# A change to a kernel

A Trainium2 kernel in Tile. Each change is traced through the code before it is run; then its result is given, and at the end why.

## The inputs

From the reference program:

~~~python
D_MODEL = 1024
BATCH = 1
SEQ = 256
DEPTH = 2
GRID_W = 64
CTX_LEN = 256
MIX_WIDTH = D_MODEL
GLA_WIDTH = MIX_WIDTH // 2
GLA_HEADS = 4
GLA_DV = GLA_WIDTH // GLA_HEADS
GLA_DK = GLA_DV // 2
GLA_KDIM = GLA_HEADS * GLA_DK
GLA_GATE_RANK = 16
GLA_GATE_NORM = 16.0
GLA_CHUNK = 64
NA_WIDTH = MIX_WIDTH - GLA_WIDTH
NA_HEADS = 8
NA_DH = NA_WIDTH // NA_HEADS
NA_WIN_H = 8
NA_WIN_W = 16
ROPE_BASE = 10000.0
D_FF = 11 * D_MODEL // 4
N_EXPERTS = 8
TOP_K = 2
D_FF_EXPERT = 7 * D_MODEL // 2
N_DENSE = (DEPTH + 1) // 2
N_MOE = DEPTH // 2
EPS = 1e-6
PROJ_SIZES = (GLA_KDIM, GLA_KDIM, GLA_WIDTH, GLA_WIDTH, 2 * GLA_GATE_RANK, NA_WIDTH, NA_WIDTH, NA_WIDTH)
PROJ_TOTAL = 2 * GLA_KDIM + 2 * GLA_WIDTH + 2 * GLA_GATE_RANK + 3 * NA_WIDTH
kernel_name = "hybrid_gla_natten_moe_dit"
_drawn_inputs = setup_inputs
def setup_inputs(seed: int = 0) -> dict:
    key = jax.random.key(seed)
    ks = jax.random.split(key, 24)
    nrm = lambda k, shape, scale: jax.random.normal(k, shape, jnp.float32) * scale
    D = D_MODEL
    return {
        "x": nrm(ks[0], (BATCH, SEQ, D), 1.0),
        "c": nrm(ks[1], (BATCH, D), 1.0),
        "ctx": nrm(ks[2], (BATCH, CTX_LEN, D), 1.0),
        "c_ctx": nrm(ks[3], (D,), 1.0),
        "w_ada": nrm(ks[4], (DEPTH, D, 6 * D), 0.5 * D ** -0.5),
        "b_ada": nrm(ks[5], (DEPTH, 6 * D), 0.02),
        "g_pre_mix": 1.0 + nrm(ks[6], (DEPTH, D), 0.02),
        "g_post_mix": 1.0 + nrm(ks[7], (DEPTH, D), 0.02),
        "g_pre_ffn": 1.0 + nrm(ks[8], (DEPTH, D), 0.02),
        "g_post_ffn": 1.0 + nrm(ks[9], (DEPTH, D), 0.02),
        "w_in": nrm(ks[10], (DEPTH, D, PROJ_TOTAL), D ** -0.5),
        "gla_w_gate": nrm(ks[11], (DEPTH, 2, GLA_GATE_RANK, GLA_KDIM), GLA_GATE_RANK ** -0.5),
        "gla_b_gate": nrm(ks[12], (DEPTH, 2, GLA_KDIM), 0.1),
        "gla_g_norm": 1.0 + nrm(ks[13], (DEPTH, GLA_DV), 0.02),
        "na_rpb": nrm(ks[14], (DEPTH, NA_HEADS, 2 * NA_WIN_H - 1, 2 * NA_WIN_W - 1), 0.1),
        "w_out": nrm(ks[15], (DEPTH, MIX_WIDTH, D), MIX_WIDTH ** -0.5),
        "ffn_w_gate": nrm(ks[16], (N_DENSE, D, D_FF), D ** -0.5),
        "ffn_w_up": nrm(ks[17], (N_DENSE, D, D_FF), D ** -0.5),
        "ffn_w_down": nrm(ks[18], (N_DENSE, D_FF, D), D_FF ** -0.5),
        "moe_w_router": nrm(ks[19], (N_MOE, D, N_EXPERTS), D ** -0.5),
        "moe_w_gate": nrm(ks[20], (N_MOE, N_EXPERTS, D, D_FF_EXPERT), D ** -0.5),
        "moe_w_up": nrm(ks[21], (N_MOE, N_EXPERTS, D, D_FF_EXPERT), D ** -0.5),
        "moe_w_down": nrm(ks[22], (N_MOE, N_EXPERTS, D_FF_EXPERT, D), D_FF_EXPERT ** -0.5),
    }
def setup_inputs(seed=0):
    import zlib
    import numpy as np
    out = dict(_drawn_inputs(seed))
    spreads = {}
    factors = {'g_post_mix': 2.848, 'na_rpb': 8.0, 'g_pre_ffn': 2.944, 'g_post_ffn': 8.0}
    for name, (base, spread) in spreads.items():
        noise = np.random.default_rng([zlib.crc32(name.encode()), seed]).standard_normal(out[name].shape)
        drawn = base * np.exp(spread * noise) if base else spread * noise
        out[name] = __import__('jax').numpy.asarray(drawn.astype(out[name].dtype))
    for name, factor in factors.items():
        out[name] = (out[name] * factor).astype(out[name].dtype)
    return out
~~~

## The kernel

This version passes the check below. Parts that the changes do not touch are left out, as marked.

~~~python
from contextlib import ExitStack
import numpy as np
import concourse.bass as bass
import concourse.tile as tile
from concourse import mybir
from concourse._compat import with_exitstack
F32 = mybir.dt.float32
F32R = mybir.dt.float32r
I32 = mybir.dt.int32
AF = mybir.ActivationFunctionType
ALU = mybir.AluOpType
AX = mybir.AxisListType
P = 128
D = 1024
KD = D // P
NT = 512
EPS = 1e-6
# ... lines 18 to 23 stand in the diff
    same = (s // 64) == (c // 64)
    groups = {}
    def put(group, name, a):
        g = groups.setdefault(group, ([], {}))
        at = sum(x.shape[1] for x in g[0])
        a = np.asarray(a, np.float32)
        g[1][name] = (at, a.shape[1])
        g[0].append(a)
    put("base", "ident", np.eye(P))
    sel = np.zeros((P, 2))
    sel[i % 32 == 0, 0] = 1.0
    sel[i % 32 == 1, 1] = 1.0
    put("base", "sel", sel)
# ... lines 37 to 48 left out
    cos, sin = np.zeros((P, 256)), np.zeros((P, 256))
    for d in range(P):
        ang = (row if d % 64 < 32 else col) * inv[d % 16]
        cos[d], sin[d] = np.cos(ang), np.sin(ang)
    put("mix", "cos", cos)
    put("mix", "sin", sin)
    for nm, le, ref in (("F", s <= c, 32), ("B", s >= c, 31)):
        r = (c // 64) * 64 + ref
        le_ref = (s <= r) if nm == "F" else (s >= r)
        put("gla", "T" + nm, np.concatenate([(same & le) * 1.0 - (same & le_ref) * 1.0, (same & le) * 1.0], 1) / 16.0)
        put("gla", "R" + nm, (same & ~le) / 16.0)
    cq = i % 64
    lo = np.clip(cq - 8, 0, 48)[:, None]
# ... lines 62 to 75 stand in the diff
    NRAW, NSPL = 5, 3
    def sbuf(**kw):
        return tc.tile_pool(reuse_waits="tile", **kw)
    pers = ctx.enter_context(sbuf(name="pers", bufs=1))
    wp = ctx.enter_context(sbuf(name="wp", bufs=1))
    dp = ctx.enter_context(sbuf(name="dp", bufs=1, space=bass.MemoryType.DRAM))
# ... lines 82 to 85 left out
    def urgent(fn):
# ... lines 87 to 90 left out
    def banks_of(wide, halves=False):
# ... lines 92 to 102 left out
    def ps():
        w, n = bank_pool[-1]
        if n is None:
            return w.tile([P, 1024], F32, tag="psw", name="psw")[:, 0:512]
        return n.tile([P, 512], F32, tag="ps", name="ps")
# ... lines 108 to 111 left out
    def load_consts(pool, group, later=False):
        arr, where = CONSTS[group]
        t = pool.tile([P, arr.shape[1]], F32, name="cst_" + group)
        def load():
            nc.sync.dma_start(t, A["c_" + group])
        if not later:
            load()
        def get(name, lo=0, n=None):
            o, w = where[name]
            return t[:, o + lo:o + (w if n is None else lo + n)]
        return (get, load) if later else get
    def wraw(src, a, pool=wp, bufs=NRAW):
# ... lines 124 to 142 stand in the diff
                return (self.extra, 1) if k % (NSPL + 1) == 0 else (wp, NSPL)
            pool, units = self.spare
            return (pool, len(units)) if k in units else (wp, NSPL)
# ... lines 146 to 152 stand in the diff
                yield from fn(*self.ready[k])
        def run(self):
            for _ in self.gen():
                pass
    def mm3(o, lr, ll, rr, rl, start, stop):
        nc.tensor.matmul(o, lr, rr, start=start, stop=False)
        nc.tensor.matmul(o, lr, rl, start=False, stop=False)
        nc.tensor.matmul(o, ll, rr, start=False, stop=stop)
    def kview(w, u, cols, rows=256):
        return w[u * rows:(u + 1) * rows, cols].rearrange("(k p) c -> p k c", p=P)
    def weave(main, filler, each):
        due = 0.0
        for i, _ in enumerate(main):
# ... lines 166 to 169 left out
        for _ in filler:
# ... lines 171 to 177 left out
        for _ in range(n):
# ... lines 179 to 196 left out
    class Right:
        def __init__(self, name):
            self.held = sbuf(name=name, bufs=1, side="right")
            self.pool = self.held.__enter__()
# ... lines 201 to 214 left out
    nc.vector.tensor_copy(selbc, B_("sel").unsqueeze(2).to_broadcast([P, 2, P]))
    HR = pers.tile([P, KD, NT], F32R, name="HR")
    HL = pers.tile([P, KD, NT], F32R, name="HL")
# ... lines 218 to 222 left out
    silu = pers.tile([P, KD, 2], F32, name="silu")
    nc.scalar.activation(silu, cond, AF.Exp, scale=-1.0)
# ... lines 225 to 231 left out
    def build_rel(l):
        src = A["rpb"]
# ... lines 234 to 238 left out
    def ada_rows(l, j, split=False):
        acc = ps()
        w = A["w_ada"][l]
        for half in range(2):
# ... lines 243 to 248 left out
        rows = ad.pool.tile([P, 512], F32, tag="adarows", bufs=2, name="adarows")
# ... lines 250 to 264 left out
        late = None
# ... lines 266 to 274 left out
    def ada_scale(l, which, k=slice(0, KD)):
        if (l, which) not in scales:
            scales[l, which] = pers.tile([P, KD, 2], F32, name=f"sc{l}{which}")
        sc = scales[l, which]
        base = 24 * which + 8
# ... lines 280 to 284 left out
    def gtb():
        return pers.tile([P, D], F32, tag="gtb", bufs=2, name="gtb")
# ... lines 287 to 314 left out
        nc.scalar.activation(xn, x, AF.Copy, scale=y)
# ... lines 316 to 359 left out
            def fn(wr, wl):
                yield from part(u, wr, wl, 0, NT)
                if u == nb - 1:
                    end()
            return fn
        return [(srcs[u], job(u)) for u in range(nb)]
    def halves_jobs(specs, between, mid=()):
        parts = [proj_T(*sp) for sp in specs]
        held = []
        def job(i, u):
            def fn(wr, wl):
                held.append((i, u, wr, wl))
                yield from parts[i][1](u, wr, wl, 0, 256)
                next(between, None)
                if i == len(parts) - 1 and u == len(parts[i][0]) - 1:
                    yield from between
                    yield from mid
                    for i2, u2, wr2, wl2 in held:
                        yield from parts[i2][1](u2, wr2, wl2, 256, NT)
                        if u2 == len(parts[i2][0]) - 1:
                            parts[i2][2]()
            return fn
        return [(src, job(i, u)) for i, p_ in enumerate(parts) for u, src in enumerate(p_[0])]
    def proj_tok_jobs(w, c0, tts, lhs, nk, after, tail=0):
        banks = {}
        nu = nk // 2
        held = {}
        def mms(u, wr, wl, tt):
            for k2 in range(2):
                kk = 2 * u + k2
                s = slice(k2 * 512, (k2 + 1) * 512)
                lr, ll = lhs(kk, slice(tt * P, (tt + 1) * P))
                mm3(banks[tt], lr, ll, wr[:, s], wl[:, s], kk == 0, kk == nk - 1)
        def job(u):
            def fn(wr, wl):
                if not banks:
                    banks.update({tt: ps() for tt in tts})
                if u < nu - tail:
                    for tt in tts:
                        mms(u, wr, wl, tt)
                        yield
                else:
                    held[u] = (wr, wl)
                if u == nu - 1:
                    for tt in tts:
                        for v in sorted(held):
                            mms(v, *held[v], tt)
                            yield
                        after(tt, banks[tt])
                        yield
            return fn
        return [((kview(w, u, slice(c0, c0 + 512)), 2), job(u)) for u in range(nu)]
    def wide_jobs(w, tts, lhs, nk, after, tail, begin=None, apart=False):
        banks, held = {}, {}
        def mms(kk, wr, wl, tt, parts):
            lr, ll = parts
            t = slice(tt * P, (tt + 1) * P)
            for a_, b_ in ((lr, wr), (lr, wl), (ll, wr)):
                for half in range(2):
                    c = slice(half * 512, (half + 1) * 512)
                    o = banks[tt][half] if apart else banks[tt][:, c]
                    nc.tensor.matmul(o, a_[:, t], b_[:, c], start=kk == 0 and b_ is wr and a_ is lr,
                                     stop=kk == nk - 1 and a_ is ll)
# ... lines 423 to 464 left out
        st = {}
# ... lines 466 to 568 left out
                    nc.tensor.matmul(pe[:, 0:256], W("R" + nm), g[i], start=i == 0, stop=i == 1)
# ... lines 570 to 591 left out
                E = gc.tile([P, 2, 256], F32, tag="E", bufs=2, name="E")
# ... lines 593 to 799 left out
            sums = mx.tile([P, arr.shape[1]], F32R, name="sums")
# ... lines 801 to 805 left out
                raw = wp.tile([P, 1024], F32, tag="raw", bufs=NRAW, name="raw")
# ... lines 807 to 883 left out
    class Out:
        def __init__(self, l):
            self.l = l
            qtts = [0, 1, 2, 3] if l == 0 else [0, 1]
            self.stream = Stream(wide_jobs(A["w_out"][l], qtts, lambda kk: (HR[:, kk, :], HL[:, kk, :]), KD,
                                           lambda *a: self.after(*a), tail=KD, begin=lambda: self.begin(), apart=l == 1))
# ... lines 890 to 895 left out
        def run(self, after, begin=log_tables):
# ... lines 897 to 901 left out
            return [self.pool.tile([P, D], F32, tag="wl", bufs=KD - NSPL, name="hs") for _ in range(2)]
    NF = FF // P
    class Dense:
        def __init__(self, *first):
            wg, wu = A["ffn_w_gate"][0], A["ffn_w_up"][0]
# ... lines 907 to 912 left out
            def both(f0):
                def after(banks):
                    for b in range(2):
                        hid = self.hid[f0 + b]
# ... lines 917 to 922 left out
        def run(self, t4, fill, gt, nxt, wx, early):
            hid, own = self.hid, range(2, 10)
            with sbuf(name="ff", bufs=1) as ff:
                hid += [None if f in own else ff.tile([P, NT], F32, name=f"hid{f}") for f in range(NF)]
                with banks_of(0):
# ... lines 928 to 930 left out
                    for f in own:
                        hid[f] = right.pool.tile([P, NT], F32, name=f"hid{f}")
                    weave(self.body.gen(), fill, 1)
                log_tables()
                with banks_of(4), sbuf(name="fd", bufs=1) as fd:
                    def hid_lhs(f):
# ... lines 937 to 942 left out
                        lo = fd.tile([P, NT], F32R, tag="hidl", bufs=4, name="hidl")
# ... lines 944 to 946 left out
                    Stream(wide_jobs(A["ffn_w_down"][0], [0, 1, 2, 3], hid_lhs, NF, post(t4, gt, nxt), tail=4),
                           spare=(fd, range(18, 20))).run()
    NFB = FFE // 512
    class Router:
        def __init__(self, mo, mg, M, sc, sh):
            self.mo, self.mg, self.M = mo, mg, M
            wro = mo.tile([P, KD, NE], F32, name="wro")
            nc.sync.dma_start(wro, A["w_router"])
            self.wsc = mo.tile([P, KD, 32], F32, name="wsc")
            nc.gpsimd.memset(self.wsc, 0.0)
            nc.vector.tensor_tensor(out=self.wsc[:, :, 0:NE], in0=wro, in1=sc[:, :, 0:1].to_broadcast([P, KD, NE]), op=ALU.mult)
            nc.vector.tensor_tensor(out=wro, in0=wro, in1=sh[:, :, 0:1].to_broadcast([P, KD, NE]), op=ALU.mult)
            wsh = mo.tile([P, NE], F32, name="wsh")
# ... lines 960 to 973 stand in the diff
            self.ss = self.mo.tile([P, 1], F32, tag="n_ss", bufs=2, name="n_ss")
            nc.scalar.activation(junk, xs[tt], AF.Square, accum_out=self.ss)
        def norm_y(self, tt):
            self.y.append(rstd_of(self.mo, self.ss, 1, 1.0 / D))
        def rows_hi(self, pool, tt):
            r = pool.tile([P, D], F32R, name=f"xr{tt}")
            lo = pool.tile([P, D], F32R, name=f"xl{tt}")
            nc.scalar.activation(r, xs[tt], AF.Copy, scale=self.y[tt])
            self.x.append((r, lo))
        def rows_lo(self, tt, c=slice(0, D)):
            r, lo = self.x[tt]
            nc.vector.scalar_tensor_tensor(out=lo[:, c], in0=xs[tt][:, c], scalar=self.y[tt], in1=r.bitcast(F32)[:, c],
                                           op0=ALU.mult, op1=ALU.subtract)
        def turn(self, tt):
            self.pts = []
            for half in range(2):
                pt = ps()
                for d in range(4):
                    k = 4 * half + d
                    nc.tensor.transpose(pt[:, d * P:(d + 1) * P], xs[tt][:, k * P:(k + 1) * P], ident)
                self.pts.append(pt)
        def turned(self, on_act=()):
            for half, pt in enumerate(self.pts):
                o, pv = self.xT[:, 4 * half:4 * half + 4, :], pt.rearrange("p (k t) -> p k t", k=4)
# ... lines 998 to 1016 left out
        def best(self, tt):
            mo, pt = self.mo, self.pt
            lg = mo.tile([P, NE], F32, name=f"lg{tt}")
            nc.vector.scalar_tensor_tensor(out=lg, in0=pt[:, 0:NE], scalar=self.y[tt], in1=self.cst, op0=ALU.mult, op1=ALU.add)
            m = mo.tile([P, 8], F32, name=f"m{tt}")
            ix = mo.tile([P, 8], mybir.dt.uint32, name=f"ix{tt}")
            nc.vector.max(m, lg)
            nc.vector.max_index(ix, m, lg)
            self.m_ix = m, ix
        def choose(self, tt):
            mo, (m, ix) = self.mo, self.m_ix
            eq = mo.tile([P, 2, NE], F32, name=f"eq{tt}")
# ... lines 1029 to 1053 stand in the diff
                w1 = mo.tile([P, 1], F32, name=f"w1{tt}")
# ... lines 1055 to 1092 stand in the diff
                             start=start, stop=stop, skip_group_check=True)
        def picked(self, pg, p, d):
            at = self.region(2 * p).start
            o = (slice(None), d, slice(at, at + 256))
            sc, sh = self.sc[:, d, 0:1], self.sh[:, d, 0:1]
# ... lines 1098 to 1105 stand in the diff
                for tt in range(2):
                    o = (2 * i + tt) * P
                    nc.tensor.transpose(pt[:, o:o + P], self.G[tt][:, i, :].bitcast(F32), ident)
            gt = self.ml.tile([P, 2, 256], F32R, tag="GT", bufs=2, name="GT")
            nc.scalar.activation(gt.rearrange("p a t -> p (a t)"), pt, AF.Copy)
            self.GT[2 * p], self.GT[2 * p + 1] = gt[:, 0, :], gt[:, 1, :]
        def acc(self, d):
            return self.acc8[d // 4 * 2 + d % 2][:, (d // 2 % 2) * 256:(d // 2 % 2 + 1) * 256]
        def first(self, tt, ds, part):
            if tt == 0 and part == 0:
                for i in (0, 1):
                    self.acc8[ds[0] // 2 + i] = ps_half()
            for d in ds:
                self.pick(self.acc(d), d, tt, part, tt == 0 and part == 0 and d % 4 < 2, tt == 1 and part == 1)
        def first_picked(self, places):
            at = self.region(0).start
            hs = [t.rearrange("p (d t) -> p d t", d=4)[:, 2 * j:2 * j + 2, :] for t in places for j in range(2)]
            def mod(q):
                for d in (2 * q, 2 * q + 1):
                    sc, sh = self.sc[:, d, 0:1], self.sh[:, d, 0:1]
# ... lines 1126 to 1151 left out
        def jobs(self):
            out = []
            for e in range(NE):
                js = self.expert(e)
                for i, (src, fn) in enumerate(js):
                    out.append((src, self.with_side(fn, e, i)))
# ... lines 1158 to 1168 stand in the diff
                if e % 2 == 1 and e + 1 < NE:
                    if i == GATHER_UNIT:
                        self.filler = self.gather(e // 2 + 1)
# ... lines 1172 to 1195 stand in the diff
                hid = st.pop((fb, "hid"))
                pt = ps()
# ... lines 1198 to 1203 stand in the diff
                    log_tables()
                nc.vector.tensor_tensor(out=tl, in0=pt, in1=tr.bitcast(F32), op=ALU.subtract)
                st[fb, "t"] = (tr, tl)
            def dn(fb, j):
                def fn(wr, wl):
                    if fb == 0 and j == 0:
                        st["y"] = [ps(), ps()]
                    tr, tl = st[fb, "t"]
# ... lines 1212 to 1240 stand in the diff
            for half in range(2):
                c = slice(half * 512, (half + 1) * 512)
# ... lines 1243 to 1260 stand in the diff
            else:
                self.late = late
    def moe(gt_mix, gt_out, out_w):
        sc, sh = scsh[-1]
        acc = xs[2:4]
        ad.close()
        rm = Right("rm")
        with sbuf(name="mo", bufs=1) as mo:
# ... lines 1269 to 1277 stand in the diff
                    nc.scalar.preload_act_table_set("natural_log_exp_and_others")
                    st.load(first)
                    st.prime(1)
                def side():
                    for _ in range(3):
                        yield
                    R.turn(0)
                    R.turned((1,))
                    R.norm_y(0)
                    st.prime(3)
# ... lines 1288 to 1301 left out
                def post1(tt, bank):
# ... lines 1303 to 1334 left out
                    E.one_hot(0, (1,))
                    R.rows_lo(1, slice(0, 512))
                    R.rows_lo(1, slice(512, D))
                    for h in range(2):
                        for part in range(2):
                            for q in (2 * h, 2 * h + 1):
                                E.first(1, (2 * q, 2 * q + 1), part)
                    E.first_picked(out_w.places())
                    st.prime(4)
                with banks_of(2, halves=True):
                    with order:
                        out_w.run(post1, begin)
# ... lines 1347 to 1354 stand in the diff
                        E.ml = held.enter_context(sbuf(name="ml", bufs=1))
                    E.make_room = make_room
                    with held, tc.manual_schedule():
                        by_hand.append(1)
                        st.run()
                        by_hand.clear()
            with banks_of(0), sbuf(name="fin", bufs=1) as fin:
                rm.close()
                u = [fin.tile([P, D], F32, name=f"f_u{tt}") for tt in range(2)]
                ss = [fin.tile([P, 1], F32, name=f"f_ss{tt}") for tt in range(2)]
                def squares():
                    for tt in range(2):
                        nc.scalar.activation(HL[:, 2 * tt:2 * tt + 2, :].rearrange("p a t -> p (a t)"), acc[tt], AF.Square,
                                             accum_out=ss[tt])
# ... lines 1369 to 1384 stand in the diff
                    squares()
                with tc.manual_schedule():
                    y = [rstd_of(mo, ss[0], 1, 1.0 / D)]
                    for tt in range(2):
                        for half in range(2):
                            if tt == 0 and half == 1:
                                y.append(rstd_of(mo, ss[1], 1, 1.0 / D))
                            c = slice(half * 512, (half + 1) * 512)
                            nc.vector.scalar_tensor_tensor(out=xs[tt][:, c], in0=u[tt][:, c], scalar=y[tt], in1=xs[tt][:, c],
                                                           op0=ALU.mult, op1=ALU.add)
                            nc.sync.dma_start(out[tt * P:(tt + 1) * P, c], xs[tt][:, c])
    class Next:
        def __init__(self, sc_sh, in_place=False):
            self.sc_sh, self.held, self.in_place = sc_sh, [], in_place
# ... lines 1399 to 1402 left out
        def turn(self, pool, h=None):
            if h is None:
                t = pool.tile([P, KD, P], F32, tag="t4", name="n_h")
                h = [t[:, 0:4, :], t[:, 4:8, :]]
            norm_T(h, *self.held.pop(0), *self.sc_sh)
        def late(self, pool, halves=None):
# ... lines 1409 to 1413 left out
    def start(sp, xT, srcs, part, end):
        raws, acc, ss = {}, {}, []
# ... lines 1416 to 1418 left out
                raws[q, u] = raw = (sp if u % 2 else wp).tile([P, 1024], F32, tag="raw", bufs=4 if u % 2 else NRAW, name="raw")
# ... lines 1420 to 1422 left out
        def ada_mm(q, u):
            if u == 0:
                acc[q] = ps()
            for k2 in range(2):
                kk = 2 * u + k2
# ... lines 1428 to 1430 left out
        def ada_copy(q):
            acc[q, 0] = ad.pool.tile([P, 512], F32, tag="adarows", bufs=2, name="adarows")
            nc.scalar.activation(acc[q, 0], acc[q], AF.Copy)
        def ada_turn(q):
            pc = ps()
# ... lines 1436 to 1449 left out
        def turn(tt):
            for d4 in range(2):
                pt = ps()
                for e in range(4):
                    nc.tensor.transpose(pt[:, e * P:(e + 1) * P], xs[tt][:, (4 * d4 + e) * P:(4 * d4 + e + 1) * P], ident)
                o, i_ = xT[d4][:, :, tt * P:(tt + 1) * P], pt.rearrange("p (d t) -> p d t", d=4)
                if d4:
                    nc.scalar.activation(o, i_, AF.Copy)
                else:
                    nc.vector.tensor_copy(o, i_)
        def modulate(q):
            sc, sh = ada_scale(0, 0, slice(2 * q, 2 * q + 2))
# ... lines 1462 to 1473 left out
            wr = wp.tile([P, 1024], F32R, tag="wr", bufs=NSPL, name="wr")
            wl = wp.tile([P, 1024], F32R, tag="wl", bufs=NSPL, name="wl")
# ... lines 1476 to 1534 left out
        nx = Next(Lazy())
# ... lines 1536 to 1542 left out
        nx = Next(Lazy(), in_place=True)
# ... lines 1544 to 1609 left out
~~~

## The check

Each version is built for the chip and then run in the instruction-level simulator with its race detector on. The run must end, and the outputs must be finite and agree with the reference within bounds. A version can fail by a data race, a semaphore race, a deadlock, NaN or inf, wrong values, a read of memory that it has not written, or a refusal by the build. The simulator fills memory that was never written with NaN and refuses most reads of bytes that still belong to an earlier tile. Tile gives a tile its slot at its first write; tiles of one tag take their slots in the order in which the code first writes them, while other ready work may be reordered; a deadlock over slots is found when the kernel is built. The race detector takes semaphore waits and drains, with what follows from them, as order. Queue order serves between TensorE's matmuls and transposes, except in the row-tile case below; on another engine it does not order a compute instruction's write after an earlier compute instruction's read, whatever the distance. It also counts as data races, when nothing orders them, two engines on one PSUM bank and 32-partition quadrant, reads included; two matmuls from different row tiles of one tiling mode into one bank and quadrant; and two Pool instructions in which different Q7 cores both read or both write the same 16 partitions, the cores being counted from each operand's start partition. A wait on an engine's compute instruction covers its earlier compute instructions. Most reads of SBUF or PSUM bytes last written under another tensor's name are refused, padding included.

## Change 1, to the kernel above

~~~diff
--- before.py
+++ after.py
@@ -18,6 +18,9 @@
 FF = 2816
 FFE = 3584
 NE = 8
+FIXED = 2
+RANKS = 3, 0, 4, 1, 5, 2
+HALF = 64
 def make_consts():
     i = np.arange(P)
     s, c = i[:, None], i[None, :]
@@ -62,14 +65,16 @@
     ck = np.arange(64)[None, :]
     put("mix", "namask", np.where((ck >= lo) & (ck < lo + 16), 0.0, -1e30))
     put("moe", "tri", s < c)
-    put("moe", "ones", np.ones((P, P)))
     put("moe", "iota", np.repeat(i[None, :], P, 0))
     put("moe", "fold", (s % 32) == np.arange(NE)[None, :])
+    put("moe", "want", np.repeat(np.array([RANKS]), P, 0))
     return {k: (np.ascontiguousarray(np.concatenate(g[0], 1)), g[1]) for k, g in groups.items()}
 CONSTS = make_consts()
 AHEAD = 3
 ROOM_UNIT, GATHER_UNIT = 72, 32
-HID_UNIT, LAST_HID_UNIT = 2, -3
+POOL_COLS = 256
+HID_UNIT, IDS_UNIT = 2, 16
+RING = 5
 @with_exitstack
 def kernel_body(ctx: ExitStack, tc: tile.TileContext, A: dict, out: bass.AP):
     nc = tc.nc
@@ -124,19 +129,24 @@
         raw = pool.tile([P, 1024], F32, tag="raw", bufs=bufs, name="raw") if bufs else pool
         nc.sync.dma_start(raw.rearrange("p (a b) -> p a b", a=a), src)
         return raw
-    def wunit(raw, pool, bufs):
+    def wunit(raw, pool, bufs, shared=0):
         wr = pool.tile([P, 1024], F32R, tag="wr", bufs=bufs, name="wr")
         wl = pool.tile([P, 1024], F32R, tag="wl", bufs=bufs, name="wl")
         nc.scalar.activation(wr, raw, AF.Copy)
-        nc.vector.tensor_tensor(out=wl, in0=raw, in1=wr.bitcast(F32), op=ALU.subtract)
+        n = 1024 - shared
+        nc.vector.tensor_tensor(out=wl[:, 0:n], in0=raw[:, 0:n], in1=wr.bitcast(F32)[:, 0:n], op=ALU.subtract)
+        if shared:
+            nc.gpsimd.tensor_tensor(out=wl[:, n:1024], in0=raw[:, n:1024], in1=wr.bitcast(F32)[:, n:1024], op=ALU.subtract)
         return wr, wl
     class Stream:
         def __init__(self, jobs, ahead=1, spare=(None, ()), extra=None):
             self.jobs, self.raw, self.ready, self.ahead, self.spare, self.extra = jobs, {}, {}, ahead, spare, extra
             self.ring = [(wp, NRAW)]
+            self.shared = lambda k: 0
         def load(self, n):
             for k in range(len(self.raw), min(n, len(self.jobs))):
-                self.raw[k] = wraw(*self.jobs[k][0], *self.ring[0])
+                src, a = self.jobs[k][0]
+                self.raw[k] = wraw(src() if callable(src) else src, a, *self.ring[0])
                 self.ring.append(self.ring.pop(0))
         def split_at(self, k):
             if self.extra:
@@ -146,7 +156,7 @@
         def prime(self, n):
             self.load(n)
             for k in range(len(self.ready), min(n, len(self.jobs))):
-                self.ready[k] = wunit(self.raw[k], *self.split_at(k))
+                self.ready[k] = wunit(self.raw[k], *self.split_at(k), self.shared(k))
         def gen(self):
             for k, (_, fn) in enumerate(self.jobs):
                 self.prime(k + 1 + self.ahead)
@@ -960,14 +970,19 @@
             nc.vector.tensor_reduce(out=wsh, in_=wro.rearrange("p k e -> p e k"), axis=AX.X, op=ALU.add)
             self.wsh = wsh
             self.ones = mo.tile([P, P], F32R, name="onesr")
-            nc.vector.tensor_copy(self.ones, M("ones"))
+            nc.vector.tensor_scalar(out=self.ones, in0=M("iota"), scalar1=0.0, scalar2=1.0, op0=ALU.mult, op1=ALU.add)
             self.tri = mo.tile([P, P], F32R, name="trir")
             nc.vector.tensor_copy(self.tri, M("tri"))
-            self.y, self.x, self.tops, self.sel, self.pos, self.wsel = [], [], [], [], [], []
+            self.y, self.x, self.tops = [], [], []
+            self.Q = mo.tile([P, 7, NE], F32, name="Q")
+            self.pos, self.sel, self.wsel = ([self.Q[:, 2 * i + tt, :] for tt in range(2)] for i in range(3))
+            nc.gpsimd.tensor_copy(self.Q[:, 6, :], M("iota", 0, NE))
+            self.base = mo.tile([P, NE], F32, name="base")
+            nc.gpsimd.memset(self.base, float(P))
             self.xT = xs[3].rearrange("p (k t) -> p k t", k=KD)
         def shift_part(self):
             pc = ps()
-            nc.tensor.matmul(pc[:, 0:NE], self.M("ones"), self.wsh, start=True, stop=True)
+            nc.tensor.matmul(pc[:, 0:NE], self.ones.bitcast(F32), self.wsh, start=True, stop=True)
             self.cst = self.mo.tile([P, NE], F32, name="cst")
             nc.vector.tensor_copy(self.cst, pc[:, 0:NE])
         def norm_sq(self, tt, junk):
@@ -1029,25 +1044,21 @@
             nc.vector.tensor_tensor(out=eq, in0=self.M("iota", 0, NE).unsqueeze(1).to_broadcast([P, 2, NE]),
                                     in1=ix[:, 0:2].unsqueeze(2).to_broadcast([P, 2, NE]), op=ALU.is_equal)
             oh1 = eq[:, 0, :]
-            s = mo.tile([P, NE], F32R, name=f"sel{tt}")
-            nc.vector.tensor_tensor(out=s, in0=oh1, in1=eq[:, 1, :], op=ALU.add)
-            self.sel.append(s)
+            nc.vector.tensor_tensor(out=self.sel[tt].bitcast(F32R), in0=oh1, in1=eq[:, 1, :], op=ALU.add)
             self.tops.append((m, oh1))
         def place_sum(self, tt):
             self.pp = ps()
             if tt == 1:
-                nc.tensor.matmul(self.pp[:, 0:NE], self.ones, self.sel[0], start=True, stop=False)
-            nc.tensor.matmul(self.pp[:, 0:NE], self.tri, self.sel[tt], start=tt == 0, stop=True)
+                nc.tensor.matmul(self.pp[:, 0:NE], self.ones, self.sel[0].bitcast(F32R), start=True, stop=False)
+            nc.tensor.matmul(self.pp[:, 0:NE], self.tri, self.sel[tt].bitcast(F32R), start=tt == 0, stop=True)
         def place(self, tt):
-            po = self.mo.tile([P, NE], F32, name=f"pos{tt}")
-            nc.vector.tensor_copy(po, self.pp[:, 0:NE])
-            self.pos.append(po)
+            nc.vector.tensor_copy(self.pos[tt], self.pp[:, 0:NE])
         def weights(self):
             mo = self.mo
             for tt, (m, oh1) in enumerate(self.tops):
                 oh2 = mo.tile([P, NE], F32, name=f"oh2{tt}")
                 pin = keep_order
-                pin(nc.vector.tensor_tensor(out=oh2, in0=self.sel[tt].bitcast(F32), in1=oh1, op=ALU.subtract))
+                pin(nc.vector.tensor_tensor(out=oh2, in0=self.sel[tt], in1=oh1, op=ALU.subtract))
                 w2 = mo.tile([P, 1], F32, name=f"w2{tt}")
                 pin(nc.vector.tensor_tensor(out=w2, in0=m[:, 1:2], in1=m[:, 0:1], op=ALU.subtract))
                 nc.scalar.activation(w2, w2, AF.Exp)
@@ -1055,38 +1066,72 @@
                 nc.vector.tensor_scalar(out=w1, in0=w2, scalar1=1.0, scalar2=None, op0=ALU.add)
                 nc.vector.reciprocal(out=w1, in_=w1)
                 nc.vector.tensor_tensor(out=w2, in0=w2, in1=w1, op=ALU.mult)
-                ws = mo.tile([P, NE], F32, name=f"wsel{tt}")
+                ws = self.wsel[tt]
                 nc.vector.tensor_scalar(out=ws, in0=oh2, scalar1=w2, scalar2=None, op0=ALU.mult)
                 nc.vector.scalar_tensor_tensor(out=ws, in0=oh1, scalar=w1, in1=ws, op0=ALU.mult, op1=ALU.add)
-                self.wsel.append(ws)
             pc = ps()
             for tt in range(2):
-                nc.tensor.matmul(pc[:, 0:NE], self.ones, self.sel[tt], start=tt == 0, stop=tt == 1)
+                nc.tensor.matmul(pc[:, 0:NE], self.ones, self.sel[tt].bitcast(F32R), start=tt == 0, stop=tt == 1)
+            self.count = mo.tile([P, NE], F32, name="count")
+            nc.vector.tensor_copy(self.count, pc[:, 0:NE])
+        def rank(self, pool):
+            mo, n = self.mo, NE - FIXED
+            key = mo.tile([P, NE], F32, name="key")
+            nc.vector.scalar_tensor_tensor(out=key, in0=self.count, scalar=float(NE), in1=self.Q[:, 6, :], op0=ALU.mult, op1=ALU.subtract)
+            key = key[:, FIXED:NE]
+            def scratch():
+                return pool.tile([P, 256], F32, tag="hg", bufs=2, name="hg")
+            at = scratch()[:, 0:n * n].rearrange("p (a b) -> p a b", a=n)
+            nc.vector.tensor_tensor(out=at, in0=key.unsqueeze(1).to_broadcast([P, n, n]),
+                                    in1=key.unsqueeze(2).to_broadcast([P, n, n]), op=ALU.is_gt)
+            rank = mo.tile([P, n], F32, name="rank")
+            nc.vector.tensor_reduce(out=rank, in_=at, axis=AX.X, op=ALU.add)
+            nc.vector.tensor_tensor(out=at, in0=rank.unsqueeze(1).to_broadcast([P, n, n]),
+                                    in1=self.M("want").unsqueeze(2).to_broadcast([P, n, n]), op=ALU.is_equal)
+            self.T = mo.tile([P, 7, NE], F32, name="T")
+            t = scratch()[:, 0:7 * n * n].rearrange("p (q a b) -> p q a b", q=7, a=n)
+            nc.vector.tensor_tensor(out=t, in0=self.Q[:, :, FIXED:NE].unsqueeze(2).to_broadcast([P, 7, n, n]),
+                                    in1=at.unsqueeze(1).to_broadcast([P, 7, n, n]), op=ALU.mult)
+            nc.vector.tensor_reduce(out=self.T[:, :, FIXED:NE], in_=t, axis=AX.X, op=ALU.add)
+            self.ids = mo.tile([P, n], I32, name="ids")
+            nc.vector.tensor_copy(self.ids, self.T[:, 6, FIXED:NE])
+            b = self.base[:, FIXED:NE]
+            nc.vector.tensor_scalar(out=b, in0=rank, scalar1=2.5, scalar2=-float(P - HALF), op0=ALU.is_gt, op1=ALU.mult)
+            nc.vector.tensor_scalar(out=b, in0=b, scalar1=float(P), scalar2=None, op0=ALU.add)
+            over = mo.tile([P, NE], F32, name="over")
+            nc.vector.tensor_tensor(out=over, in0=self.count, in1=self.base, op=ALU.subtract)
             cm = mo.tile([P, 1], F32, name="cm")
-            nc.vector.tensor_reduce(out=cm, in_=pc[:, 0:NE], axis=AX.X, op=ALU.max)
+            nc.vector.tensor_reduce(out=cm, in_=over, axis=AX.X, op=ALU.max)
+            nc.vector.tensor_scalar(out=cm, in0=cm, scalar1=512.0, scalar2=None, op0=ALU.add)
             self.most = mo.tile([P, 1], I32, name="most")
             nc.vector.tensor_copy(self.most, cm)
+        def table(self, p, tt):
+            t = self.Q if p < FIXED else self.T
+            return [t[:, 2 * i + tt, p:p + 1] for i in range(3)]
     class Experts:
-        def __init__(self, R, base, sc, sh, acc):
-            self.R, self.base, self.sc, self.sh, self.sums = R, base, sc, sh, acc
-            self.G, self.GT, self.acc8, self.late, self.filler = {}, {}, {}, None, None
+        def __init__(self, R, rest, sc, sh, acc):
+            self.R, self.rest, self.sc, self.sh, self.sums = R, rest, sc, sh, acc
+            self.G, self.GT, self.acc8, self.late, self.filler, self.todo = {}, {}, {}, None, None, []
+        def small(self, e):
+            return not self.rest and e >= FIXED and e % 2 == 0
+        def of(self, e, tt):
+            return self.R.table(e if not self.rest else 0, tt) if not self.rest else \
+                [self.rest_pos[tt][:, e:e + 1], self.R.sel[tt][:, e:e + 1], self.R.wsel[tt][:, e:e + 1]]
         def region(self, e):
             at = ((e // 2 + 1) % 2) * 256 + (e % 2) * P
             return slice(at, at + P)
         def one_hot(self, p, tts=(0, 1)):
-            R, mg, base = self.R, self.R.mg, self.base
-            io = R.M("iota")
+            R, mg = self.R, self.R.mg
             for tt in tts:
-                pos = R.pos[tt]
-                if base:
-                    pos = mg.tile([P, NE], F32, tag="pos2", bufs=2, name="pos2")
-                    nc.vector.tensor_scalar(out=pos, in0=R.pos[tt], scalar1=-float(base), scalar2=None, op0=ALU.add)
                 G = mg.tile([P, 2, P], F32R, tag=f"G{tt}", bufs=2, name=f"G{tt}")
                 for i in range(2):
                     e = 2 * p + i
+                    pos, sel, _ = self.of(e, tt)
+                    io, o = R.M("iota"), G[:, i, :]
+                    if self.small(e):
+                        io, o = io[:, 0:HALF].unsqueeze(1).to_broadcast([P, 2, HALF]), o.rearrange("p (a s) -> p a s", a=2)
                     eng, pin = (nc.gpsimd if tt else nc.vector, keep_order) if p else (nc.vector, lambda ins: ins)
-                    pin(eng.tensor_scalar(out=G[:, i, :], in0=io, scalar1=pos[:, e:e + 1],
-                                          scalar2=R.sel[tt].bitcast(F32)[:, e:e + 1], op0=ALU.is_equal, op1=ALU.mult))
+                    pin(eng.tensor_scalar(out=o, in0=io, scalar1=pos, scalar2=sel, op0=ALU.is_equal, op1=ALU.mult))
                 self.G[tt] = G
         def pick(self, pg, d, tt, part, start, stop):
             nc.tensor.matmul(pg, self.R.x[tt][part][:, d * P:(d + 1) * P], self.G[tt].rearrange("p e s -> p (e s)"),
@@ -1098,8 +1143,14 @@
             nc.scalar.activation(HR[o], pg, AF.Identity, scale=sc, bias=sh)
             h = self.ml.tile([P, 256], F32, tag="hg", bufs=2, name="hg")
             nc.vector.tensor_scalar(out=h, in0=pg, scalar1=sc, scalar2=sh, op0=ALU.mult, op1=ALU.add)
-            eng = nc.gpsimd if d % 2 else nc.vector
-            eng.tensor_tensor(out=HL[o], in0=h, in1=HR[o].bitcast(F32), op=ALU.subtract)
+            engs = nc.gpsimd, nc.vector
+            if not self.small(2 * p):
+                engs[d % 2].tensor_tensor(out=HL[o], in0=h, in1=HR[o].bitcast(F32), op=ALU.subtract)
+                return
+            mid = slice(at + HALF, at + P)
+            engs[d % 2].tensor_tensor(out=HR[:, d, mid], in0=h[:, HALF:P], in1=HR[:, d, at:at + HALF].bitcast(F32), op=ALU.subtract)
+            o = (slice(None), d, slice(at + P, at + 256))
+            engs[1 - d % 2].tensor_tensor(out=HL[o], in0=h[:, P:256], in1=HR[o].bitcast(F32), op=ALU.subtract)
         def places(self, p):
             pt = ps()
             for i in range(2):
@@ -1158,11 +1209,18 @@
             return out
         def with_side(self, fn, e, i):
             def g(wr, wl):
+                step = self.todo.pop(0) if self.todo else None
                 yield from fn(wr, wl)
-                if e == 0 and i == ROOM_UNIT and self.base == 0:
+                if step:
+                    step()
+                if not self.rest and e == 0 and i == ROOM_UNIT:
                     self.make_room()
                     self.places(0)
                     self.R.weights()
+                    self.R.rank(self.ml)
+                if not self.rest and e == 1 and i == IDS_UNIT:
+                    self.ids = [nc.values_load(self.R.ids[0:1, p:p + 1], engines=[mybir.EngineType.SP], min_val=0, max_val=NE - 1)
+                                for p in range(NE - FIXED)]
                 if i == 1 and self.late is not None:
                     self.late()
                     self.late = None
@@ -1172,24 +1230,75 @@
                     if i >= GATHER_UNIT and i % 4 == 0:
                         next(self.filler, None)
             return g
+        def weight(self, name, e, rows, cols):
+            w = A[name]
+            if self.rest or e < FIXED:
+                return w[0, e:e + 1, rows, cols]
+            return lambda: w[0, bass.ds(self.ids[e - FIXED], 1), rows, cols]
         def expert(self, e):
-            wg, wu, wd = A["moe_w_gate"][0, e], A["moe_w_up"][0, e], A["moe_w_down"][0, e]
-            slot = self.region(e)
+            slot, small = self.region(e), self.small(e)
             st = {}
-            def gu(fb, which, u):
+            def mms(o, hi, lo, r, l, start, stop):
+                if small:
+                    nc.tensor.matmul(o, hi, r, start=start, stop=False)
+                    nc.tensor.matmul(o, hi, l, start=False, stop=stop)
+                else:
+                    mm3(o, hi, lo, r, l, start, stop)
+            def halves(bank, out):
+                t = self.mw.tile([P, 512], F32, tag="hid", bufs=2, name="hid")
+                return [lambda: nc.scalar.activation(t[0:HALF, :], bank[HALF:P, :], AF.Copy),
+                        lambda: nc.vector.tensor_tensor(out=t[0:HALF, :] if out is None else out, in0=bank[0:HALF, :],
+                                                        in1=t[0:HALF, :], op=ALU.add)], t
+            def gate_done(fbs):
+                if not small:
+                    for fb in fbs:
+                        st[fb, "hid"] = hid = self.mw.tile([P, 512], F32, tag="hid", bufs=2, name="hid")
+                        nc.scalar.activation(hid, st.pop((fb, 0)), AF.Silu)
+                    return
+                a = []
+                for fb in fbs:
+                    st[fb, "hid"] = h = self.mw.tile([P, 512], F32, tag="tl", bufs=2, name="hz")
+                    a.append(halves(st.pop((fb, 0)), h[0:HALF, :])[0])
+                def silu(fb):
+                    h = st[fb, "hid"][0:HALF, :]
+                    nc.scalar.activation(h, h, AF.Silu)
+                a[0][0]()
+                if len(a) > 1:
+                    self.todo += [lambda: (a[0][1](), a[1][0]()), lambda: (a[1][1](), silu(fbs[0])), lambda: silu(fbs[1])]
+                else:
+                    self.todo += [a[0][1], lambda: silu(fbs[0])]
+            def up_done(fbs):
+                if not small:
+                    def mul(fb):
+                        hid = st[fb, "hid"]
+                        nc.vector.tensor_tensor(out=hid, in0=hid, in1=st.pop((fb, 1)), op=ALU.mult)
+                    mul(fbs[0])
+                    self.todo += [(lambda: mul(fbs[1])) if len(fbs) > 1 else None] + [None] * (HID_UNIT - 2)
+                    for fb in fbs:
+                        self.todo += [lambda fb=fb: turn(fb), None]
+                    return
+                a = [halves(st.pop((fb, 1)), None) for fb in fbs]
+                def mul(n):
+                    h = st[fbs[n], "hid"][0:HALF, :]
+                    nc.gpsimd.tensor_tensor(out=h, in0=h, in1=a[n][1][0:HALF, :], op=ALU.mult)
+                a[0][0][0]()
+                if len(a) > 1:
+                    self.todo += [lambda: (a[0][0][1](), a[1][0][0]()), lambda: (a[1][0][1](), mul(0)), lambda: mul(1)]
+                else:
+                    self.todo += [a[0][0][1], lambda: mul(0), None]
+                for fb in fbs:
+                    self.todo += [lambda fb=fb: turn(fb), None]
+            def gu(fbs, which, u, n):
                 def fn(wr, wl):
-                    if u == 0:
-                        st[fb, which] = ps()
-                    b = st[fb, which]
-                    for k2 in range(2):
-                        kk = 2 * u + k2
-                        s = slice(k2 * 512, (k2 + 1) * 512)
-                        mm3(b, HR[:, kk, slot], HL[:, kk, slot], wr[:, s], wl[:, s], kk == 0, kk == KD - 1)
-                    if which == 1 and u == 3:
-                        hid = self.mw.tile([P, 512], F32, tag="hid", bufs=2, name="hid")
-                        nc.scalar.activation(hid, st.pop((fb, 0)), AF.Silu)
-                        nc.vector.tensor_tensor(out=hid, in0=hid, in1=st.pop((fb, 1)), op=ALU.mult)
-                        st[fb, "hid"] = hid
+                    for b, fb in enumerate(fbs):
+                        if u == 0:
+                            st[fb, which] = ps()
+                        for k2 in range(2 // len(fbs)):
+                            kk = u * 2 // len(fbs) + k2
+                            s = slice((b + k2) * 512, (b + k2 + 1) * 512)
+                            mms(st[fb, which], HR[:, kk, slot], HL[:, kk, slot], wr[:, s], wl[:, s], kk == 0, kk == KD - 1)
+                    if u == n - 1:
+                        (up_done if which else gate_done)(fbs)
                     yield
                 return fn
             def turn(fb):
@@ -1198,6 +1307,13 @@
                 for j in range(4):
                     nc.tensor.transpose(pt[:, j * P:(j + 1) * P], hid[:, j * P:(j + 1) * P], ident)
                 tr = self.mw.tile([P, 512], F32R, tag="tr", bufs=2, name="tr")
+                if small:
+                    hi, lo = (tr.rearrange("p (j a s) -> p j a s", j=4, a=2)[:, :, a, :] for a in range(2))
+                    pv = pt.rearrange("p (j t) -> p j t", j=4)[:, :, 0:HALF]
+                    nc.scalar.activation(hi, pv, AF.Copy)
+                    nc.vector.tensor_tensor(out=lo, in0=pv, in1=hi.bitcast(F32), op=ALU.subtract)
+                    st[fb, "t"] = (tr, tr)
+                    return
                 tl = self.mw.tile([P, 512], F32R, tag="tl", bufs=2, name="tl")
                 nc.scalar.activation(tr, pt, AF.Copy)
                 if e == NE - 1 and fb == NFB - 1:
@@ -1212,29 +1328,33 @@
                     s = slice(j * P, (j + 1) * P)
                     for half in range(2):
                         c = slice(half * 512, (half + 1) * 512)
-                        mm3(st["y"][half], tr[:, s], tl[:, s], wr[:, c], wl[:, c], fb == 0 and j == 0, fb == NFB - 1 and j == 3)
+                        mms(st["y"][half], tr[:, s], tl[:, s], wr[:, c], wl[:, c], fb == 0 and j == 0, fb == NFB - 1 and j == 3)
                     if fb == NFB - 1 and j == 3:
                         self.scatter(e, st["y"])
                     yield
                 return fn
-            def with_turn(fn, fb):
-                def g(wr, wl):
-                    yield from fn(wr, wl)
-                    turn(fb)
-                return g
-            def gate_up(fb):
-                cols = slice(fb * 512, (fb + 1) * 512)
-                return [((kview(w, u, cols), 2), gu(fb, i, u)) for i, w in enumerate((wg, wu)) for u in range(4)]
-            def down(fb):
-                return [((wd[fb * 512 + j * P:fb * 512 + (j + 1) * P, :].unsqueeze(1), 1), dn(fb, j)) for j in range(4)]
-            jobs = gate_up(0)
-            for fb in range(1, NFB):
-                nx = gate_up(fb)
-                nx[HID_UNIT] = (nx[HID_UNIT][0], with_turn(nx[HID_UNIT][1], fb - 1))
-                jobs += nx
-                jobs += down(fb - 1)
-            jobs[LAST_HID_UNIT] = (jobs[LAST_HID_UNIT][0], with_turn(jobs[LAST_HID_UNIT][1], NFB - 1))
-            return jobs + down(NFB - 1)
+            def gate_up(fbs):
+                cols = slice(fbs[0] * 512, (fbs[-1] + 1) * 512)
+                a = 2 // len(fbs)
+                n = KD // a
+                out = []
+                for i, name in enumerate(("moe_w_gate", "moe_w_up")):
+                    for u in range(n):
+                        src = self.weight(name, e, slice(u * a * P, (u + 1) * a * P), cols)
+                        out.append(((self.seen(src, a), a), gu(fbs, i, u, n)))
+                return out
+            def down(fbs):
+                return [((self.seen(self.weight("moe_w_down", e, slice(fb * 512 + j * P, fb * 512 + (j + 1) * P), slice(0, D)), 1), 1),
+                         dn(fb, j)) for fb in fbs for j in range(4)]
+            groups = [range(f, min(f + 2, NFB)) for f in range(0, NFB, 2)]
+            jobs = gate_up(groups[0])
+            for g, h in zip(groups, groups[1:]):
+                jobs += gate_up(h) + down(g)
+            return jobs + down(groups[-1])
+        def seen(self, src, a):
+            def view(ap):
+                return ap.rearrange("o (k p) c -> p (o k) c", p=P)
+            return (lambda: view(src())) if callable(src) else view(src)
         def scatter(self, e, ys):
             yr = self.ml.tile([P, D], F32R, tag="yr", name="yr")
             yl = self.ml.tile([P, D], F32R, tag="yl", name="yl")
@@ -1243,18 +1363,18 @@
                 nc.scalar.activation(yr[:, c], ys[half], AF.Copy)
                 nc.vector.tensor_tensor(out=yl[:, c], in0=ys[half], in1=yr[:, c].bitcast(F32), op=ALU.subtract)
             def late():
-                GT, wsel, acc = self.GT[e], self.R.wsel, self.sums
+                GT, acc = self.GT[e], self.sums
                 for tt in range(2):
+                    wsel = self.of(e, tt)[2]
                     for half in range(2):
                         c = slice(half * 512, (half + 1) * 512)
                         pa = ps()
                         nc.tensor.matmul(pa, GT[:, tt * P:(tt + 1) * P], yr[:, c], start=True, stop=False)
                         nc.tensor.matmul(pa, GT[:, tt * P:(tt + 1) * P], yl[:, c], start=False, stop=True)
-                        if e == 0 and self.base == 0:
-                            nc.vector.tensor_scalar(out=acc[tt][:, c], in0=pa, scalar1=wsel[tt][:, e:e + 1], scalar2=None,
-                                                    op0=ALU.mult)
+                        if e == 0 and not self.rest:
+                            nc.vector.tensor_scalar(out=acc[tt][:, c], in0=pa, scalar1=wsel, scalar2=None, op0=ALU.mult)
                         else:
-                            nc.vector.scalar_tensor_tensor(out=acc[tt][:, c], in0=pa, scalar=wsel[tt][:, e:e + 1],
+                            nc.vector.scalar_tensor_tensor(out=acc[tt][:, c], in0=pa, scalar=wsel,
                                                            in1=acc[tt][:, c], op0=ALU.mult, op1=ALU.add)
             if e == NE - 1:
                 late()
@@ -1269,9 +1389,10 @@
             M = load_consts(mo, "moe")
             with sbuf(name="mg", bufs=1) as mg:
                 R = Router(mo, mg, M, sc, sh)
-                E = Experts(R, 0, sc, sh, acc)
+                E = Experts(R, False, sc, sh, acc)
                 st = Stream(E.jobs(), ahead=AHEAD, extra=rm.pool)
                 st.ring = [(wp, NRAW)] * NRAW + [(rm.pool, 6)] * 6
+                st.shared = lambda k: POOL_COLS if k >= AHEAD + 1 else 0
                 order = tc.manual_schedule()
                 first = len(st.ring)
                 def begin():
@@ -1347,8 +1468,8 @@
                 with banks_of(0), sbuf(name="rm3", bufs=1) as rm3, sbuf(name="mw", bufs=1) as mw:
                     E.mw, held, rm4 = mw, ExitStack(), sbuf(name="rm4", bufs=1)
                     some = [(rm4.__enter__(), 3)] * 3 + [(t, 0) for t in acc]
-                    st.ring = [(rm3, 5)] * 5 + some + [(gtb(), 0)] + st.ring
-                    st.load(first + 11)
+                    st.ring = [(rm3, RING)] * RING + some + [(gtb(), 0)] + st.ring
+                    st.load(first + RING + 6)
                     def make_room():
                         rm4.__exit__(None, None, None)
                         st.ring = [p for p in st.ring if p not in some]
@@ -1369,16 +1490,19 @@
                         (nc.gpsimd if tt else nc.vector).tensor_tensor(out=u[tt], in0=acc[tt], in1=gt_out[0], op=ALU.mult)
                 with tc.manual_schedule():
                     squares()
-                most = nc.values_load(R.most[0:1, 0:1], min_val=0, max_val=256)
-                with tc.If(most > P):
+                most = nc.values_load(R.most[0:1, 0:1], min_val=0, max_val=1024)
+                with tc.If(most > 512):
                     with sbuf(name="mg2", bufs=1) as mg, sbuf(name="mw2", bufs=1) as mw:
                         R.mg = mg
                         R.x = []
                         for tt in range(2):
                             R.rows_hi(mg, tt)
                             R.rows_lo(tt)
-                        E = Experts(R, P, sc, sh, acc)
+                        E = Experts(R, True, sc, sh, acc)
                         E.mw = E.ml = mw
+                        E.rest_pos = [mw.tile([P, NE], F32, name=f"rest{tt}") for tt in range(2)]
+                        for tt in range(2):
+                            nc.vector.tensor_tensor(out=E.rest_pos[tt], in0=R.pos[tt], in1=R.base, op=ALU.subtract)
                         for _ in E.gather(0):
                             pass
                         Stream(E.jobs()).run()
~~~

### Trace

1. The diff, hunk by hunk.
 - Constants: `FIXED=2`, `RANKS`, `HALF=64`; "ones" leaves the moe constants and "want" (6 columns) enters; `HID_UNIT` stays 2, `RING=5`.
 - `wunit`: part of `wl` goes to GpSimd. `Stream.load` accepts callable sources.
 - Router: `Q` [P,7,8] holds pos, sel, wsel and ids; `rank` builds `T`, `ids`, `base`, `most`.
 - Experts: even experts from 2 on are "small", with 64 slots duplicated. `picked` puts the low part into `HR` columns at+64..at+128.
 - `expert`: blocks go in groups of two; `turn` moves into the `todo` list; the tags "hid", "tl", "tr" (2 slots each) are reused, and "tl" also carries `hz`.
 - `scatter`, `moe`: weights come through `of`; the overflow test becomes `most > 512`.

2. `wunit`: with `shared=256`, `n=768`. Vector writes `wl[:, 0:768]` and GpSimd writes 768:1024, so all 1024 columns are written. Both operands are SBUF, which is legal for GpSimd. `wr` is complete from ScalarE, and Tile tracks that dependency.

3. Is the replacement for "ones" sound? `iota*0+1` gives 1.0 on finite iota, written as F32R; `shift_part` reads it through `bitcast`. The name stays the same tile, and the value is exact.

4. `Q`: rows 0..5 come from `place`, `choose` and `weights`, row 6 from the iota copy. `rank` is called after `R.weights()`, so all seven rows are written. `base` columns 0:2 come from the memset and 2:8 from `rank`. `t` needs 7*36=252 of the 256 scratch columns, and `at` needs 36. The key `8*count - id` is distinct for each expert, so ranks are a permutation of 0..5. RANKS gives ranks 3, 4, 5 to positions 2, 4, 6, the small ones, and rank > 2.5 sets base to 64. Consistent.

5. Dynamic weights: is `ids` loaded before use? `values_load` is traced at e=1, i=16. Expert 2's first load is traced when the lookahead reaches it: an expert has 4 groups. A two-block group has 8 gate, 8 up and 8 down units; the last has 4+4+4. That is 84 units. The raw ring has about 11 places, and expert 2 is still about 67 units away at i=16. The id exists by then.

6. Small arithmetic: the bank has rows 0..63 for hi and 64..127 for lo. ScalarE copies rows 64..128 to `t[0:64]`, and Vector then adds one PSUM and one SBUF operand starting at partition 0. That obeys the single-PSUM-input rule in the Trainium skill's PSUM page. In the scatter the duplicated rows of `GT` sum hi and lo. The values close.

7. Slots of "tr", large expert 0, NFB=7, groups (0,1), (2,3), (4,5), (6). The job order is `jobs += gate_up(h) + down(g)`: gate_up(0,1), gate_up(2,3), down(0,1), and so on. For a large pair, `up_done` appends `[mul1] + [None]*0 + [turn0, None, turn1, None]`. A step is popped before `fn` and runs after it, so the steps begin on the unit after the last up unit.
 - After gate_up(0,1): `turn(0)` and `turn(1)` run after units 1 and 3 of gate_up(2,3) and fill both "tr" slots. Those tiles are first read by down(0,1), 16 units after gate_up(2,3) begins.
 - After gate_up(2,3): the next units are down(0,1), numbered 0..7. Block 0's `tr` is read by units 0..3, block 1's by units 4..7. `turn(2)` comes after unit 1, `turn(3)` after unit 3.

8. Can `turn(2)` go through? It needs block 0's slot, which frees after unit 3. At k=1 the stream primes `k+1+ahead` = 5 units, 0..4, so the splits of units 2 and 3 are already issued on ScalarE. The PE runs its transposes, then units 2 and 3, and the slot frees. With per-engine order this one passes; with whole-code order it would already be stuck.

9. Can `turn(3)` go through? Its `nc.scalar.activation(tr, pt, AF.Copy)` is the fourth "tr" tile and takes block 1's slot, which frees only after unit 7's matmuls read `tr`. At k=3 the stream has primed 7 units, 0..6. Unit 7's `nc.scalar.activation(wr, raw, AF.Copy)` is issued by prime at k=4, after this `tr` write on ScalarE. So `tr` waits for PE unit 7, unit 7 waits for `wr`, and `wr` stands behind `tr` in ScalarE's order. The PSUM page gives ScalarE's queue as strict FIFO, and the run is under `with held, tc.manual_schedule()`. That is a cycle. "tl" has the same shape, with two slots written by Vector ahead of unit 7's `wl`.

10. Does the old code explain why two slots sufficed? It turned block fb-1 inside gate_up(fb) at unit 2, with down(fb-1) right after, and the preceding down(fb-2) already issued. At most one further tile was pending. The new grouping keeps four tiles wanted against two slots, so the count really changed. In a small pair the turns come at steps 3 and 5, where prime(9) covers unit 7; only whole-code order would block that one.

11. A second place: small `hid`. `gate_done` writes only `h[0:HALF, :]` of `hz` (tag "tl"), and later steps write rows 0:64 as well. The unchanged `nc.tensor.transpose(pt[:, ...], hid[:, j * P:(j + 1) * P], ident)` reads all 128 partitions. Rows 64..127 were last written by a `tl` tile of expert 1. The outputs from them are discarded by `[:, :, 0:HALF]`, yet the read itself is of another tile's bytes. This would be met at expert 2 if the build gave a schedule.

12. PSUM banks: two gate, two up, two `y`, one `pt` and one more fit in eight, if `banks_of(0)` gives eight narrow ones; its lines are left out.

13. Weighing: the "tr"/"tl" slot cycle arises in expert 0 and would be found at build, before any simulated read. It depends on the manual schedule keeping code order on ScalarE, whose implementation is not printed. Should work be reordered past it, the stale-row read of step 11 follows at run time. The forecast is a deadlock over slots, with a refused read as the next most likely failure.

Verdict before the run: it deadlocks (chance of passing: 5 in 100).

### Result

The version deadlocked.

~~~text
DeadlockException: Deadlock detected!
Tile tr_8729 (needed by I-8731, InstActivation from kernel.py::1318) is waiting for a slot of tag 'tr' (without tag= or offset=, a tile's tag is its name) of pool 'mw' (bufs=2); all of that tag's slots are held by tr_8493, tr_8694.
Tile raw_9035 (needed by I-9036, InstDMACopy from kernel.py::130) is waiting for a slot of tag 'raw' (without tag= or offset=, a tile's tag is its name) of pool 'rm4' (bufs=3); all of that tag's slots are held by raw_8733, raw_8746, raw_9013.
If the tiles on a line above must be live at the same time, raise bufs= for their tag or give some of them another tag.
  line 1730, in kernel: with tile.TileContext(nc) as tc:
~~~

## Trying a fix

Step 9 found it: `tr_8729`, line 1318, is `turn(3)`; `tr_8694` is `turn(2)`, and `tr_8493` is block 1's, read until unit 7, whose `raw_8733` awaits a split behind I-8731. `HID_UNIT` must delay large turns. The second line follows. Step 11's unwritten rows are mended too.

~~~diff
--- before.py
+++ after.py
@@ -74,5 +74,5 @@
 ROOM_UNIT, GATHER_UNIT = 72, 32
 POOL_COLS = 256
-HID_UNIT, IDS_UNIT = 2, 16
+HID_UNIT, IDS_UNIT = 4, 16
 RING = 5
 @with_exitstack
@@ -1306,5 +1306,6 @@
                 pt = ps()
                 for j in range(4):
-                    nc.tensor.transpose(pt[:, j * P:(j + 1) * P], hid[:, j * P:(j + 1) * P], ident)
+                    rows = HALF if small else P
+                    nc.tensor.transpose(pt[:, j * P:j * P + rows], hid[0:rows, j * P:(j + 1) * P], ident[0:rows, 0:rows])
                 tr = self.mw.tile([P, 512], F32R, tag="tr", bufs=2, name="tr")
                 if small:
~~~

With 4, large turns follow units 3 and 5, as small ones do. At unit 5 the stream has primed units 0 to 8, so unit 7 needs nothing behind the `tr` or `tl` write. Turns still end before the next `gate_done`, and no tile is added. Small transposes read only the 64 written rows, and `pv` reads only their columns. The left-out gather, bank counts and the space total remain risks, but a pass is likely. Chance of passing: 77 in 100.

The patched version was refused by the build.

~~~text
DOES NOT COMPILE: [INTERNAL_ERROR] [NCC_INLA001] Unhandled exception with message: === BIR verification failed ===
Reason: Instruction output is consumed by FP32r matmult I-8071 but is not rounded to FP32r
Instruction: I-7819
Opcode: TensorCopy
Instruction Source: (TensorCopy: I-7819)Source Kernel "kernel:"File "kernel.py",line 979
Output index: 0
Argument AP:
Access Pattern: [[56,128],[1,8]]
Offset: 48
Memory Location: {Q_7818}@SB<0,126592>(128x224)#Internal DebugInfo: <Q_7818||[128, 7, 8]>
[cut]
~~~

### A second try, on top of the first

The run bears out the first cause: the slot deadlock is gone, and a build refusal that it hid now shows. `Q_7818` is the F32 tile `Q`. Writer I-7819, line 979, copies the iota into row 6 (offset 48, 8 columns) without FP32r rounding, yet FP32r matmul I-8071 is given `Q` as an operand. `choose` rounds the `sel` rows at offsets 16 and 24, but likely the verifier asks it of every writer of the memory location. The line that set this off makes `self.sel` slices of `Q`. The matmuls of `place_sum` and `weights` need an F32R tile whose every writer rounds; a plain copy can feed `Q`. Making all of `Q` F32R would also round `wsel`. The message is cut after its first frames.

~~~diff
--- before.py
+++ after.py
@@ -974,5 +974,5 @@
             self.tri = mo.tile([P, P], F32R, name="trir")
             nc.vector.tensor_copy(self.tri, M("tri"))
-            self.y, self.x, self.tops = [], [], []
+            self.y, self.x, self.tops, self.selr = [], [], [], []
             self.Q = mo.tile([P, 7, NE], F32, name="Q")
             self.pos, self.sel, self.wsel = ([self.Q[:, 2 * i + tt, :] for tt in range(2)] for i in range(3))
@@ -1045,11 +1045,14 @@
                                     in1=ix[:, 0:2].unsqueeze(2).to_broadcast([P, 2, NE]), op=ALU.is_equal)
             oh1 = eq[:, 0, :]
-            nc.vector.tensor_tensor(out=self.sel[tt].bitcast(F32R), in0=oh1, in1=eq[:, 1, :], op=ALU.add)
+            s = mo.tile([P, NE], F32R, name=f"sel{tt}")
+            nc.vector.tensor_tensor(out=s, in0=oh1, in1=eq[:, 1, :], op=ALU.add)
+            self.selr.append(s)
+            nc.vector.tensor_copy(self.sel[tt], s.bitcast(F32))
             self.tops.append((m, oh1))
         def place_sum(self, tt):
             self.pp = ps()
             if tt == 1:
-                nc.tensor.matmul(self.pp[:, 0:NE], self.ones, self.sel[0].bitcast(F32R), start=True, stop=False)
-            nc.tensor.matmul(self.pp[:, 0:NE], self.tri, self.sel[tt].bitcast(F32R), start=tt == 0, stop=True)
+                nc.tensor.matmul(self.pp[:, 0:NE], self.ones, self.selr[0], start=True, stop=False)
+            nc.tensor.matmul(self.pp[:, 0:NE], self.tri, self.selr[tt], start=tt == 0, stop=True)
         def place(self, tt):
             nc.vector.tensor_copy(self.pos[tt], self.pp[:, 0:NE])
@@ -1072,5 +1075,5 @@
             pc = ps()
             for tt in range(2):
-                nc.tensor.matmul(pc[:, 0:NE], self.ones, self.sel[tt].bitcast(F32R), start=tt == 0, stop=tt == 1)
+                nc.tensor.matmul(pc[:, 0:NE], self.ones, self.selr[tt], start=tt == 0, stop=tt == 1)
             self.count = mo.tile([P, NE], F32, name="count")
             nc.vector.tensor_copy(self.count, pc[:, 0:NE])
~~~

No FP32r matmul reads `Q` any more, and each `sel` tile has one writer, which rounds. The copied values are 0 and 1, so `T`, the one-hots and the weights are unchanged. Two tiles of 8 columns and two small Vector copies are added. The other FP32r operands printed are written as F32R. What remains is that the simulator has not yet run the dynamic weight loads, the small experts or the left-out gather; a pass is still the likelier outcome. Chance of passing: 75 in 100.

The patched version passed the check.

The run confirms both repairs together, in the simulator and not on a chip. The patch cures the slot cycle; it gives up only earlier large turns and `sel` living in `Q` alone. It leaves `turn(3)` dependent on `AHEAD`, since unit 7 still follows it. The sliced transpose was not tested alone, so its need is unproven. Both forecasts point at the left-out gather, unread.

## Why change 1 failed

On an engine whose order is kept by hand, a write that takes a used slot must not stand ahead of anything that the slot's last reader needs. The rule comes from the code and the build's message; the Trainium skill's PSUM page adds that ScalarE's queue is strict FIFO. Before the change, `turn(fb - 1)` ran inside `gate_up(fb)`, with the earlier down units already issued.

The second fault's rule comes from the build's refusal: a TensorCopy that writes an FP32r matmul's operand must round to FP32r. Likely the verifier applies it to the whole tile, since row 6 of `Q` is no part of the `sel` slices. Before the change, each `sel` was an F32R tile of its own with one rounding writer, and the ids were not kept beside it.

On a chip. The build stops while the instructions are being ordered, so no program exists and nothing reaches a chip.

The trace in hindsight. The forecast was right. Step 9 decided it, and reached the real cycle.

Step 4's "Consistent" covers values and rows, but the trace nowhere checks the dtype of `Q`'s writers against the FP32r matmuls. That fault stood behind the deadlock, and the first try missed it too.

The first two builds stopped before any read, and the patched version no longer reads step 11's unwritten rows. Step 13's "the stale-row read of step 11 follows at run time" is false, and so is step 11's "This would be met at expert 2 if the build gave a schedule": with the cycle out of the way, the build would have refused the version over `Q` before any run.

Step 5's "about 11 places" is false: the ring has 5+3+2+1+11 = 22 before `make_room`, and 17 by the printed lines once the five in `some` go.

Step 10's "four tiles wanted" is false at the stall: three, two holding and one waiting.

The result settles the doubt over `tc.manual_schedule()`, on which step 13 leaned unseen. Step 12 rested on left-out lines; the passing run bears out that the banks suffice.

To carry over. When blocks are regrouped under a hand-kept order, recount the live tiles of each tag at every new allocation, and check that whatever the last reader of the slot to be reused needs from the writing engine is issued there ahead of the write that takes the slot. When tiles are merged into one, check that every writer still meets what each reader demands of the dtype.
